# A change to a kernel

A Trainium2 kernel in raw Bass. Each change is traced through the code before it is run; then its result is given, and at the end why.

## The inputs

From the reference program:

~~~python
D_MODEL = 1024
BATCH = 1
SEQ = 512
DEPTH = 1
DEC_BATCH = 1
DEC_SEQ = 1024
PAST_LEN = 128
D_RNN = 1280
N_LRU_BLOCKS = 8
LRU_BLOCK = D_RNN // N_LRU_BLOCKS
LRU_C = 8.0
LRU_CONV_W = 4
LRU_CONV_PAD = (2, 1)
HEAD_DIM = 128
N_HEADS = D_MODEL // HEAD_DIM
N_KV_HEADS = 2
GROUP = N_HEADS // N_KV_HEADS
WINDOW = 128
BLOCK = 128
N_BUCKETS = 32
MAX_DISTANCE = 128
Q_DIM = N_HEADS * HEAD_DIM
KV_DIM = N_KV_HEADS * HEAD_DIM
D_FF = 3 * D_MODEL
FFN_CONV_W = 3
FFN_CONV_PAD = (1, 1)
ALPHA = (2.0 * DEPTH) ** 0.25
BETA = (8.0 * DEPTH) ** -0.25
LN_EPS = 1e-5
NEG_INF = -1e30
SPLIT_SIZES = (D_RNN, D_RNN, Q_DIM, KV_DIM, KV_DIM, D_MODEL, D_MODEL)
SPLIT_IDX = tuple(sum(SPLIT_SIZES[:i + 1]) for i in range(len(SPLIT_SIZES) - 1))
D_IN = sum(SPLIT_SIZES)
V_OFF = 2 * D_RNN + Q_DIM + KV_DIM
kernel_name = "hybrid_rglru_swa_encoder"
~~~

The reference program's inputs, by name, type and shape:

~~~text
x_prompt: float32 [1, 512, 1024]
x_sample: float32 [1, 1024, 1024]
rel_table: float32 [32, 8]
w_in: float32 [1, 1024, 6144]
b_in: float32 [1, 6144]
w_lru_conv: float32 [1, 4, 1280]
b_lru_conv: float32 [1, 1280]
w_rg_a: float32 [1, 2, 8, 160, 160]
b_rg_a: float32 [1, 2, 8, 160]
w_rg_x: float32 [1, 2, 8, 160, 160]
b_rg_x: float32 [1, 2, 8, 160]
lru_lambda: float32 [1, 2, 1280]
w_lru_out: float32 [1, 1280, 1024]
attn_sink: float32 [1, 8]
w_attn_out: float32 [1, 1024, 1024]
w_o: float32 [1, 1024, 1024]
b_o: float32 [1, 1024]
ln1_g: float32 [1, 1024]
ln1_b: float32 [1, 1024]
w_up: float32 [1, 1024, 6144]
b_up: float32 [1, 6144]
w_ffn_conv: float32 [1, 3, 6144]
b_ffn_conv: float32 [1, 6144]
w_down: float32 [1, 3072, 1024]
b_down: float32 [1, 1024]
ln2_g: float32 [1, 1024]
ln2_b: float32 [1, 1024]
~~~

## The kernel

This version passes the check below. Parts that the changes do not touch are left out, as marked.

~~~python
import math
from contextlib import ExitStack, contextmanager
import numpy as np
import concourse.bass as bass
from concourse import mybir
F32 = mybir.dt.float32
F32R = mybir.dt.float32r
ALU = mybir.AluOpType
ACT = mybir.ActivationFunctionType
P = 128
D_MODEL = 1024
KD = D_MODEL // P
D_RNN = 1280
BLOCKS = 8
# ... lines 15 to 17 left out
RT = BLOCKS + BLOCKS // HALF
HEADS = 8
KV = 2
GROUP = HEADS // KV
D_FF = 3 * D_MODEL
FT = D_FF // P
FG = 4
NG = FT // FG
CH = 512
# ... lines 27 to 34 left out
SEQS = (1024, 512)
NAMES = ("x_sample", "x_prompt")
TMAX = max(SEQS)
# ... lines 38 to 50 left out
MIX_AT = (LEAD, LEAD_AT[1] + LEAD)
# ... lines 52 to 65 left out
def first_slab(q, phase):
    return q * SLABS_SEQ + FIRST[phase]
# ... lines 68 to 103 left out
HALF_FT = FT // 2
PRODUCTS = ("A11.B11", "A12.B21", "S2.T2", "S1.T1", "S3.T3", "S4.B22", "A22.T4")
# ... lines 106 to 108 left out
STEPS = HALF_FT * len(PRODUCTS)
RING = 4
RAWS = 5
# ... lines 112 to 130 left out
T_GROUPS = HALF_FT * CH // T_COLS
# ... lines 132 to 138 left out
def kept_split(s):
    return s >= 2 * HALF_FT and s % 3 != 0
# ... lines 141 to 148 stand in the diff
def splits_kept(s, ring):
    return sum(1 for r in range(s + 1) if kept_split(r) and r % ring == s % ring)
SHORT_ROUNDS = [("W", s) for s in range(W_AHEAD)]
for _s in range(STEPS):
    if _s + W_AHEAD in RAW_STEPS:
        SHORT_ROUNDS.append(("W", _s + W_AHEAD))
    SHORT_ROUNDS.append(("H", _s))
SHORT_S_AT = {}
for _c in range(HALF_FT // CHUNK):
    SHORT_S_AT[4 + 2 * _c], SHORT_S_AT[10 + 4 * _c] = ("S1", _c), ("S2", _c)
    SHORT_S_AT[41 + 4 * _c], SHORT_S_AT[43 + 4 * _c] = ("S3", _c), ("S4", _c)
SHORT_S = [SHORT_S_AT[_s] for _s in sorted(SHORT_S_AT)]
def build(nc, A, out):
    ctx = ExitStack()
    with ctx:
        base = 16512
        spot = [base]
        def place(name, shape, dtype=F32, at=None):
            size = int(np.prod(shape[1:])) * 4
            if at is None:
                at = spot[0]
                spot[0] = at + (size + 127) // 128 * 128
                assert spot[0] <= 229344, (name, spot[0])
            return nc.alloc_sbuf_tensor_at(name, shape, dtype, offset=at)
# ... lines 173 to 186 left out
        turn = spot[0]
# ... lines 188 to 204 left out
        X = [wide, narrow]
# ... lines 206 to 276 left out
        h_short = [[place(f"hs{k}{c}", [P, CHUNK, SEQS[1]], at=a) for c, a in enumerate(z)] for k, z in enumerate((
            [at_x + 32 * 1024 + 8192 * c for c in range(3)],
# ... lines 279 to 284 stand in the diff
        part(at_h + (FG + 2) * TMAX * 4)
        down_row = place("down_row", [P, D_MODEL])
# ... lines 287 to 291 left out
        def half(q, slot, t):
# ... lines 293 to 317 left out
        acc_down = place("acc_down", [P, TMAX // P, D_MODEL], at=at_h)
# ... lines 319 to 347 left out
        y_dram = [scratch(f"y_dram{q}", (RT, P, T)) for q, T in enumerate(SEQS)]
# ... lines 349 to 351 left out
        z1_dram = scratch("z1_dram", (SEQS[0] // P, P, D_MODEL))
# ... lines 353 to 364 left out
        def of_each(name):
            return [sem(f"{name}_{q}") for q in range(len(SEQS))]
# ... lines 367 to 374 left out
        slab_done = sem("slab_done")
        cols_in = sem("cols_in")
        consts_in = sem("consts_in")
# ... lines 378 to 414 left out
        shift_ready = PerSeq("shift_ready")
        exp_done = PerSeq("exp_done")
        probs_ready = PerSeq("probs_ready")
# ... lines 418 to 424 left out
        y_head = PerSeq("y_head")
        y_split = PerSeq("y_split")
        at_in = PerSeq("at_in")
        y_in = [PerSeq(f"y_in{i}") for i in range(RT // 2)]
# ... lines 429 to 434 left out
        x_tok_in = [PerSeq(f"x_tok_in{i}") for i in range(4)]
# ... lines 436 to 456 left out
        out_stored = [sem(f"out_stored{i}") for i in range(2)]
# ... lines 458 to 476 left out
        class Reused:
            def __init__(self, s, before):
                self.sem, self.before = s, before
            def need(self, eng, value):
                eng.wait_ge(self.sem, self.before + value)
        blocks_all = KV * SEQS[0] // P
        raw_landed = [Reused(z[0], 16 * KD) for z in (*gate_loaded, *mix_stored)] + [Reused(y_in[4][0], 16)]
        t_made = Reused(q_ready[0], 2 * RT)
        t_in = [Reused(input_gated[0], RT), Reused(u_split[0], RT)]
        t_stored = [Reused(root_done[0], 2 * RT), Reused(raw_read[0], RT)]
        pair_in = [Reused(stack_moved[0], 48 * BLOCKS), Reused(rest_moved[0], 64 * (BLOCKS + 1)), Reused(y_stored[0], 16 * (RT + 1))]
        own_in = [Reused(rel_stored, 32), Reused(consts_in, 48), Reused(cols_in, 16)]
        h_summed = Reused(exp_done[0], blocks_all)
        w_kept = [Reused(w_saved[i], 16 * TOTAL[0][i]) for i in range(RING)]
        rest_in = [Reused(t_in[z].sem, t_in[z].before + 64 * t_uses(T_GROUPS, z)) for z in range(2)]
        rest_made = Reused(t_made.sem, t_made.before + T_GROUPS)
        rest_saved = [Reused(t_stored[z].sem, t_stored[z].before + 64 * t_uses(T_GROUPS, z)) for z in range(2)]
        short_raw_in = [Reused(y_in[i][1], 32) for i in range(RT // 2 - 1)] + [Reused(y_in[RT // 2 - 1][1], 16)]
        short_kept_in = [Reused(z[1], 0) for z in (*z_stored, *z_loaded)] + [Reused(z[1], 16 * KD) for z in (*gate_loaded, *mix_stored)]
        short_rounded = Reused(down_rounded, 2 * STEPS)
        short_w_split = Reused(sem("short_w_split"), 0)
        short_h_split = Reused(s_split, 4 * FAST)
        short_h_summed = Reused(form_added, 4 * FAST)
        short_used = Reused(step_used, STEPS)
# ... lines 501 to 508 left out
        class Order:
            def __init__(self, eng, s):
                self.eng, self.sem, self.count, self.turns = eng, s, 0, 0
            def __call__(self, ins):
                self.count += 1
                ins.then_inc(self.sem, 1)
                self.eng.wait_ge(self.sem, self.turns + self.count)
# ... lines 516 to 519 left out
            def need(self, value):
                self.eng.wait_ge(self.sem, value)
# ... lines 522 to 530 left out
        def end_phase(eng, number, wait=True):
            eng.drain().then_inc(phase_end, 1)
            if wait:
                eng.wait_ge(phase_end, 3 * number)
# ... lines 535 to 564 left out
        def group_free(eng, q, p):
            if p >= (2 + AHEAD if q else 2):
                last = proj_order[p - 2]
                if last[0] == "u":
                    eng.wait_ge(raw_read[q], channel_at[last[1:]] + 1)
                else:
                    eng.wait_ge(proj_evac[q], gelu_at[last] + 1)
# ... lines 572 to 607 left out
        def wait_pair_slots(eng, j):
            if isinstance(j, int) and j == 0:
                eng.wait_ge(back[0], 2 * KD)
                for i in range(2):
                    eng.wait_ge(z_stored[i][0], 16 * (KD // 2 + 4))
            elif isinstance(j, int) and j == 1:
                eng.wait_ge(slab_done, first_slab(0, "mlp") + 6)
            else:
                eng.wait_ge(form_used, 7 * j - 8)
        def kept_tile(name, k):
            return kept[name][k // CHUNK][:, k % CHUNK, :]
        def kept_landed(eng, name, c):
            if name == "A11" and c == 0:
                pair_in[0].need(eng, 48)
            elif name[1] == "2":
                pair_in[c].need(eng, 32 if c else 48)
            else:
                own_in[c].need(eng, 32 if name == "A12" and c else 16)
        def w_slot(s):
            return (W_early if s < RING else W_down)[s % RING]
        S_HOME = {"S1": "A21", "S2": "A11", "S3": "A21", "S4": "A12"}
        def h_source(s):
            name, k = product_of(s).split(".")[0], s % HALF_FT
            if s < RING:
# ... lines 632 to 639 left out
        def short_w_ready(eng, s):
            if kept_split(s):
                short_kept_in[s % W_RING].need(eng, 16 * splits_kept(s, W_RING))
            else:
                short_w_split.need(eng, raws_split(s))
        def out_sem(q, tt):
            return out_stored[0 if tt in (0, SEQS[q] // P - 1) else 1]
        def out_count(q):
            return 2 * (q + 1), sum(T // P - 2 for T in SEQS[:q + 1])
        Y_FILL = ({(6, 1): range(0, 2), (7, 0): range(2, 5), (7, 1): range(5, 8)},
                  {(3, 1): range(0, 4)})
# ... lines 651 to 656 stand in the diff
            return q * len(phases) + phases.index(phase) + 1
        def gate_banks(T):
# ... lines 659 to 661 left out
        def stack_rests(eng, q, T, h, jj):
            eng.wait_ge(u_split[q], channel_at[(h, REST_TILE)] + 1)
            rows = slice(REST * jj, REST * (jj + 1))
            for n, src in enumerate((ur_head, ur_tail, ur_head)):
                eng.dma_start(u_stack[REST * n:REST * (n + 1), 0:T].bitcast(F32), src[rows, 0:T].bitcast(F32)).then_inc(stack_moved[q], 16)
        def move_rest_gates(eng, q, T, h, jj):
            eng.wait_ge(gate_evac[q], 5 * (HALF * h + jj + 1) + gate_banks(T))
# ... lines 669 to 675 left out
        def store_y(eng, q, T, h, jj):
            tile, number = feature_tile(h, jj), 5 * h + jj
            eng.wait_ge(y_ready[q], number + 2)
            eng.dma_start(y_dram[q][tile, :, :], tau[number % 2][0][:, 0:T]).then_inc(y_stored[q], 16)
        with nc.Block() as block:
            @block.sync
            def _(sp):
# ... lines 683 to 689 left out
                def fetch(free, s, slot, width=D_MODEL):
                    sp.wait_ge(slab_done, free)
                    sp.dma_start(slabs[1][slot][:, :, 0:width].bitcast(F32), w_split[s, :, :, 0:width]).then_inc(w_landed[slot], 16)
                def stack_second(q, T, h):
                    sp.wait_ge(slab_done, first_slab(q, "lru") + slab_at[("gates", h, 0)] + 3)
# ... lines 695 to 727 left out
                def two_at_a_time(phase, array, width, width_ahead, between=lambda: None):
                    s0 = first_slab(0, phase)
                    for k in range(2):
                        load(s0 + k, k, array[k, :, :], width)
                        save(s0 + k - 2, k, width_ahead)
                        if phase == "attn" and order_lru[s0 + k - 2][0] == "gates":
                            sp.dma_start(gs_dram[blk, :, :], gs[:, :].bitcast(F32)).then_inc(gs_saved, 16)
                    between()
                    with sp.Fori(0, SLABS[phase] // 2 - 1) as i:
                        for k in range(2):
                            load(s0 + 2 * i + k + 2, k, array[2 * i + k + 2, :, :], width)
# ... lines 739 to 747 stand in the diff
                def load_quarters(j):
                    k, c, z = j // 2, T_COLS * (j % 2), T_SETS[j]
                    if t_uses(j, z):
                        t_stored[z].need(sp, 64 * t_uses(j, z))
                    for n, rows, at in (("B12", k, CH), ("B11", k, 0), ("B22", k + HALF_FT, CH), ("B21", k + HALF_FT, 0)):
# ... lines 753 to 759 left out
                for n in range(SLABS["attn"]):
# ... lines 761 to 765 left out
                    if j == 0:
                        sp.wait_ge(phase_end, 3 * end_of(0, "lru"))
                        sp.wait_ge(gs_saved, 16 * BLOCKS)
# ... lines 769 to 788 left out
                def store_normed(tt):
                    sp.wait_ge(normed[0], tt + 1)
                    sp.dma_start(z1_dram[tt, :, :], acc[:, tt, :]).then_inc(z_stored[tt // 4][0], 16)
# ... lines 792 to 840 left out
                def w_source(name, k):
                    if name[0] == "T":
                        return t_dram[name][k, :, :]
                    return A["w_down"][k + (HALF_FT if name[1] == "2" else 0), :, (CH if name[2] == "2" else 0):(2 * CH if name[2] == "2" else CH)]
                def load_w(s):
                    if s >= RAWS:
                        sp.wait_ge(step_split, 2 * (s - RAWS) + 2)
                    sp.dma_start(w_raw[s % RAWS][:, :], w_source(product_of(s).split(".")[1], s % HALF_FT)).then_inc(raw_landed[s % RAWS].sem, 16)
                def load_h(k):
                    sp.dma_start(H_down[k][:, 1, :].bitcast(F32), h_dram[k, :, 0:CH]).then_inc(h_landed[k][0], 16)
                def load_kept(name, c):
                    k0 = CHUNK * c + (HALF_FT if name[2] == "2" else 0)
                    at = 0 if name[1] == "1" else CH
                    if name[2] == "2" and k0 + CHUNK == FT:
                        sp.wait_ge(h_stored, 16 * FT)
                    landed_kept = pair_in if name[1] == "2" or (name, c) == ("A11", 0) else own_in
                    sp.dma_start(kept[name][c][:, :, :],
                                 h_dram[k0:k0 + CHUNK, :, at:at + CH].rearrange("k p t -> p k t")).then_inc(landed_kept[c].sem, 16)
                save_forms(FAST - 1, 1, up_slab(FT - 1, 0))
                store_h(FAST - 1)
                sp.wait_ge(form_added, 4 * FAST)
                for z in range(2):
                    t_stored[z].need(sp, 64 * t_uses(T_GROUPS, z))
                for s in range(RAWS):
# ... lines 865 to 872 left out
                sp.wait_ge(form_saved[1][0], FORM_BASE + 24 * FAST)
                load_h(3)
# ... lines 875 to 882 stand in the diff
                        sp.dma_start(f_dram[s - 2 * HALF_FT, :, :, :], w_slot(s)[:, :, :].bitcast(F32)).then_inc(w_kept[s % RING].sem, 16)
# ... lines 884 to 890 stand in the diff
                sp.wait_ge(plain_saved, 16 * 4 * PLAIN)
                for slot in range(4):
                    sp.wait_ge(w_saved[slot], 16 * TOTAL[0][slot])
                sp.wait_ge(wo_saved, 16 * 6)
                sp.wait_ge(gs_saved, 16 * BLOCKS)
                T = SEQS[1]
                last_gates = None
                sp.wait_ge(step_split, 2 * (first_step("A22.T4") + CHUNK))
                for n, (kind, h, jj) in enumerate(order_lru):
# ... lines 900 to 911 left out
                    if kind == "gates":
                        blk = HALF * h + jj
                        if blk:
                            sp.wait_ge(slab_done, last_gates + 3)
# ... lines 916 to 936 left out
                rest_load.update({("y_lru", 2 * i): 20 + i for i in range(2)})
                rest_save = {("attn", 9 + i): i for i in range(19)}
                rest_save.update({("y_lru", 0): 19, ("y_lru", 1): 20, ("y_lru", 4): 21})
                for phase, width in (("attn", D_MODEL), ("y_lru", SLAB), ("y_attn", D_MODEL)):
# ... lines 941 to 953 stand in the diff
                            sp.wait_ge(phase_end, 3 * end_of(1, "attn"))
                            fetch(free, FIRST["w_o"] + k, slot_of(1, "w_o", k))
                fetch(first_slab(1, "mlp") - SLABS["w_o"] - 4 + 3, FIRST["w_o"] + 6, slot_of(1, "w_o", 6))
                fetch(first_slab(1, "w_o") + 2, FIRST["w_o"] + 7, slot_of(1, "w_o", 7))
                s0 = first_slab(1, "mlp")
                for z, count in enumerate((12, 10)):
                    rest_saved[z].need(sp, 16 * count)
                def load_short_raw(s):
                    r = RAW_STEPS.index(s)
                    if r >= RAWS:
                        short_w_split.need(sp, r - RAWS + 1)
                    sp.dma_start(w_raw[r % RAWS][:, :], w_source(product_of(s).split(".")[1], s % HALF_FT)).then_inc(short_raw_in[r % RAWS].sem, 16)
                def load_short_kept(s):
                    short_used.need(sp, s - W_RING + 1)
                    sp.dma_start(W_short[s % W_RING][:, :, :].bitcast(F32), f_dram[s - 2 * HALF_FT, :, :, :]).then_inc(short_kept_in[s % W_RING].sem, 16)
                for n in range(2 * FT):
                    if n == 1:
                        sp.wait_ge(res_taken[1], T // P - 2)
                    if n == 2:
# ... lines 973 to 987 stand in the diff
                pool.sem_inc(split_done, 2)
                def split(s, slot, landed, width, saves):
                    pool.wait_ge(raw_in[slot], landed)
                    pool.wait_ge(slab_done, s + 1)
# ... lines 992 to 994 left out
                    order(pool.tensor_scalar(half(0, slot, 0)[:, 0:width], raw[slot][:, 0:width], 1.0, 1.0, ALU.mult, ALU.mult))
                    return pool.tensor_tensor(half(0, slot, 1)[:, 0:width], raw[slot][:, 0:width],
# ... lines 997 to 1006 left out
                if True:
# ... lines 1008 to 1036 left out
                    for n in range(SLABS["y_lru"]):
                        split(s0 + n, n % 2, landed(s0, n // 2, n % 2), SLAB,
                              use(0, "y_lru", n) - 1).then_inc(split_done, 1)
# ... lines 1040 to 1042 left out
                    for phase, width in (("y_attn", D_MODEL),):
                        s0 = first_slab(q, phase)
                        with order.loop(SLABS[phase] // 2, 2) as i:
                            for k in range(2):
                                split(s0 + 2 * i + k, k, landed(s0, i, k), width,
                                      use(0, phase, k) - 1 + i).then_inc(split_done, 1)
                                pool.wait_ge(split_done, s0 + 2 * i + k + 3)
                    s0 = first_slab(q, "w_o")
                    for k in range(KD):
                        pool.wait_ge(raw_in[k % 2], landed(s0, k // 2, 0))
                        if k < 2:
                            pool.wait_ge(slab_done, first_slab(q, "y_lru") + SLABS["y_lru"] + 2)
                        elif k < 6:
                            pool.wait_ge(slab_done, s0 + 2)
# ... lines 1057 to 1063 left out
                    def split_plain(p, k):
                        n = 2 * p + k
                        pool.wait_ge(raw_in[k], 16 * (RAW_UP + p + 1))
                        if n == 0:
                            pool.wait_ge(slab_done, s0 - SLABS["w_o"] + 3)
# ... lines 1069 to 1111 left out
            def _(pe):
                pe.sem_inc(slab_done, 2)
# ... lines 1114 to 1125 left out
                def slab_in(q, phase, n):
                    if q == 0:
                        pe.wait_ge(split_done, first_slab(q, phase) + n + 3)
                    else:
                        pe.wait_ge(w_landed[slot_of(q, phase, n)], 16 * use(q, phase, n))
# ... lines 1131 to 1134 left out
                def project(group, T, phase, n, nk=KD, rhs=x_rhs, ready=None):
                    slab_in(q, phase, n)
                    product(group, T, nk, slab_lhs(slot_of(q, phase, n)), rhs, ready).then_inc(slab_done, 1)
                for q, T in enumerate(SEQS):
# ... lines 1139 to 1217 left out
                    for kv in range(KV):
# ... lines 1219 to 1276 left out
                        def turn(n):
# ... lines 1278 to 1344 left out
                    nt = T // P
# ... lines 1346 to 1544 left out
                    if q + 1 < len(SEQS):
# ... lines 1546 to 1551 left out
                        pe.wait_ge(down_added[0], drained("A22.T4", 3))
                    else:
                        pe.wait_ge(down_added[q], short_drained("A22.T4", 1))
                    end_phase(pe, end_of(q, "mlp"), wait=False)
            @block.scalar
            def _(act):
# ... lines 1558 to 1569 left out
                def head_of_x(q, k):
                    act.wait_ge(x_landed[next(i for i in range(KD // 2) if k < X_PARTS[i + 1])], 16 * (q + 1))
                    A1(X[q][0][:, k, 0:SEQS[q]], x_in[q][:, k, 0:SEQS[q]], ACT.Copy).then_inc(x_head_done, 1)
                load_x(0)
                for q, T in enumerate(SEQS):
# ... lines 1575 to 1587 left out
                    def make_constants():
                        act.wait_ge(rel_mm, 1)
                        A1(rel_row[:, :], ps[0:HEADS, 7, :], ACT.Copy).then_inc(consts_made, 1)
# ... lines 1591 to 1595 left out
                    def take_projection(e, dst, func, b):
                        n = proj_at[e]
                        act.wait_ge(slab_done, s0 + slab_at[e] + 3)
                        A1(dst, psum(group_of(q, n), T), func, bias=b).then_inc(proj_evac[q], 1)
                    def take_channels(h, jj):
                        e, k = ("u", h, jj), HALF * h + jj
                        tile = feature_tile(h, jj)
                        act.wait_ge(slab_done, s0 + slab_at[e] + 3)
# ... lines 1604 to 1642 left out
                    if q:
                        act.wait_ge(out_stored[1], 16 * out_count(0)[1])
                    take("g", 0, 0)
                    for h in range(2):
                        for jj in range(HALF):
# ... lines 1648 to 1657 left out
                            act.wait_ge(slab_done, s0 + slab_at[("gates", h, jj)] + 3)
# ... lines 1659 to 1687 left out
                    def evict(kv, n):
                        g = 6 * kv + n
                        act.wait_ge(slab_done, first_slab(q, "attn") + KV_AT[kv] + n + 3)
# ... lines 1691 to 1716 left out
                    def mix_gate(m, slab, src):
                        act.wait_ge(slab_done, slab + 3)
# ... lines 1719 to 1724 left out
                        act.wait_ge(mix_taken[q], m + 1)
                        act.dma_start(gate_dram[q][m, :, :], mix_out[m % 2][:, 0:T]).then_inc(mix_stored[m % 2][q], 16)
# ... lines 1727 to 1733 stand in the diff
                        act.wait_ge(rel_stored, 32)
                        act.dma_start(bias[:, :, :], bass.AP(rel_dram.tensor, kv * GROUP * P * RELW + P - 1,
# ... lines 1736 to 1746 left out
                        def exps(n):
# ... lines 1748 to 1750 left out
                            act.wait_ge(shift_ready[q], blk + 1)
# ... lines 1752 to 1758 left out
                        def heads_of(n):
# ... lines 1760 to 1764 left out
                            for i in range(hi - lo):
                                act.wait_ge(probs_turned[q], before + i + 1)
                                A1(PTH[:, i, :], ps[:, 4 + i, :], ACT.Copy).then_inc(pt_head[q], 1)
                            if kv and n >= nb - 2:
                                heads_of_y(Y_SPLIT[q][1 if n == nb - 2 else 3])
                            for m in fills(n):
                                half = (m - MIX_AT[kv]) % per_block
# ... lines 1772 to 1776 left out
                            A1(AOH[blk % 3][:, :], ps[:, 7, :], ACT.Copy).then_inc(ao_head[q], 1)
# ... lines 1778 to 1832 left out
                    nt = T // P
                    TH = T // 2
                    def load_x_tok(tt):
                        act.dma_start(x_tok[tt % 4], A[f"x{q}"][tt * P:(tt + 1) * P, :]).then_inc(x_tok_in[tt % 4][q], 16)
                    for tt in range(4):
                        if tt % 2 == 0:
                            act.wait_ge(slab_done, s0 + 1 + tt // 2)
# ... lines 1840 to 1873 left out
                    def long_up():
                        def round_x(n, name, low):
                            A1(XT[n][0][:, :, :], low, ACT.Copy).then_inc(t_rounded, 1)
                        def plain_pair(p):
                            for k, dst in enumerate((lv_raw, lg_raw)):
                                act.wait_ge(slab_done, s0 + 2 * p + k + 3)
# ... lines 1880 to 1905 left out
                        def round_plain_form(j, side, n):
                            A1(forms[side][n][:, 0, :], weight_raw(n), ACT.Copy).then_inc(form_rounded, 1)
# ... lines 1908 to 1917 left out
                        def round_sum(j, side, n):
                            act.wait_ge(form_added, added_count(j, n))
                            A1(forms[side][n][:, 0, :], form_sum[side][n][:, :], ACT.Copy).then_inc(form_rounded, 1)
# ... lines 1921 to 1982 left out
                        act.wait_ge(slab_done, s0 + 6)
                        A1(x_form("T4", 0), x1b[:, half_k:KD, :], ACT.Copy).then_inc(t_rounded, 1)
# ... lines 1985 to 1999 left out
                        def round_step(s):
# ... lines 2001 to 2013 left out
                            A1(w_slot(s)[:, 0, :], w_raw[s % RAWS][:, :], ACT.Copy).then_inc(down_rounded, 1)
                            if s < RING:
                                act.wait_ge(h_landed[slot][0], H_BASE + 16)
                            elif name[0] == "S":
# ... lines 2018 to 2020 left out
                            A1(H_down[slot][:, 0, :], h_source(s), ACT.Copy).then_inc(down_rounded, 1)
                        pair_period(FAST - 1, 1, ahead=False, early=range(RING))
                        gate_centre(FT - 1)
                        gelu(FT - 1)
# ... lines 2025 to 2034 stand in the diff
                        act.wait_ge(t_rounded, 4)
                        act.wait_ge(h_ready, FT)
                        for s in range(6, X_LOADS):
                            round_step(s)
                            if s == 7:
                                load_row(l_down, "b_down", rows_in)
                            if s == 8:
# ... lines 2042 to 2051 stand in the diff
                                act.wait_ge(h_stored, 16 * FT)
                                load_row(l_b2, "ln2_b", affine_in)
                        return round_step
                    def short_up():
                        def evict(p, k):
                            act.wait_ge(slab_done, s0 + 2 * p + k + 3)
# ... lines 2058 to 2063 left out
                        def round_w(s):
# ... lines 2065 to 2068 left out
                            A1(W_short[s % W_RING][:, 0, :], w_raw[r % RAWS][:, :], ACT.Copy).then_inc(short_rounded.sem, 1)
                        def round_h(s):
# ... lines 2071 to 2075 left out
                            else:
                                act.wait_ge(h_made, k + 1 + HALF_FT * (name[2] == "2"))
                            A1(H_short[s % H_RING][:, 0, :], short_h(s), ACT.Copy).then_inc(short_rounded.sem, 1)
# ... lines 2079 to 2091 left out
                        for s in range(SHORT_EARLY, STEPS):
                            step(s)
                            if s == 12:
                                act.wait_ge(slab_done, s0 + 2 * FT + 2)
# ... lines 2096 to 2136 left out
                    if q + 1 == len(SEQS):
                        for k in range(2):
                            act.wait_ge(out_stored[k], 16 * out_count(q)[k])
# ... lines 2140 to 2144 left out
            def _(dve):
# ... lines 2146 to 2149 left out
                def tell(ins, s, value):
                    ins.then_inc(s, 1)
                    dve.wait_ge(s, value)
# ... lines 2153 to 2188 left out
                for q, T in enumerate(SEQS):
# ... lines 2190 to 2241 left out
                    def split_next():
                        dve.wait_ge(slab_done, s0 + slab_at[("gates", 1, 0)] + 3)
# ... lines 2244 to 2252 left out
                    for h in range(2):
                        for jj in range(HALF):
                            blk = HALF * h + jj
                            if blk < BLOCKS - 1 and blk != HALF:
                                dve.wait_ge(slab_done, s0 + slab_at[("gates", h, jj)] + 3)
# ... lines 2258 to 2286 left out
                        dve.sem_inc(s[q], n)
                    nb = T // P
# ... lines 2289 to 2295 stand in the diff
                            dve.wait_ge(v_turned[q], kv + 1)
                            vps = ps[:, TURN_BANK[kv]:TURN_BANK[kv] + T // CH, :].rearrange("p a b -> p (a b)")
# ... lines 2298 to 2378 left out
                    for m in range(KD):
                        dve.wait_ge(slab_done, s0 + m + 3)
# ... lines 2381 to 2387 left out
                    for m in range(KD):
                        mixed = gate_in[q][m % 2][:, 0:T]
                        dve.wait_ge(slab_done, s0 + m + 3)
# ... lines 2391 to 2412 left out
                    nt = T // P
                    TH = T // 2
                    def prepare(tt):
                        dve.wait_ge(x_tok_in[tt % 4][q], 16 * (tt // 4 + 1))
                        order(V.scalar_tensor_tensor(out=x_tok[tt % 4], in0=x_tok[tt % 4], scalar=ALPHA, in1=bo_row,
                                                     op0=ALU.mult, op1=ALU.add))
                    def add_residual(tt):
                        if tt < nt - 1:
                            dve.wait_ge(mixed_full[q], tt + 1)
                        else:
                            dve.wait_ge(slab_done, s0 + KD + 2)
# ... lines 2424 to 2492 left out
                        a11, a12, a21, a22 = (short_tile(z, c) for z in ("A11", "A12", "A21", "A22"))
# ... lines 2494 to 2509 left out
                    def short_drain(name, t):
                        i, half = {"A11.B11": (0, 0), "A12.B21": (0, 0), "S2.T2": (0, 1), "S1.T1": (1, 1), "S3.T3": (1, 1),
# ... lines 2512 to 2583 left out
                    def wait_sums(j):
# ... lines 2585 to 2587 left out
                        if isinstance(j, int) and j < 2:
                            dve.wait_ge(slab_done, s0 + 4)
# ... lines 2590 to 2593 left out
                            ins = V.tensor_tensor(total["S1"], weight_raw("A21"), weight_raw("A22"), ALU.add)
# ... lines 2595 to 2598 left out
                            ins = V.tensor_tensor(total["S2"], total["S1"], weight_raw("A11"), ALU.subtract)
# ... lines 2600 to 2666 left out
                    def split_step(s):
                        slot = s % RING
                        dve.wait_ge(down_rounded, 2 * s + 1)
                        V.tensor_tensor(w_slot(s)[:, 1, :], w_raw[s % RAWS][:, :], w_slot(s)[:, 0, :].bitcast(F32),
                                        ALU.subtract).then_inc(step_split, 1)
                        dve.wait_ge(down_rounded, 2 * s + 2)
                        V.tensor_tensor(H_down[slot][:, 1, :], h_source(s), H_down[slot][:, 0, :].bitcast(F32),
# ... lines 2674 to 2680 stand in the diff
                    def sum_h(name, j):
                        c = j // 2
                        a11, a12, a21, a22 = (kept[z][c][:, 2 * (j % 2):2 * (j % 2) + 2, :] for z in ("A11", "A12", "A21", "A22"))
                        if name == "S1":
                            kept_landed(dve, "A21", c)
                            ins = V.tensor_tensor(a21, a21, a22, ALU.add)
                        elif name == "S2":
                            kept_landed(dve, "A11", c)
                            dve.wait_ge(step_split, 2 * (first_step("A11.B11") + 2 * j + 2))
                            h_summed.need(dve, sums_made("S1", 2 * j))
                            ins = V.tensor_tensor(a11, a21, a11, ALU.subtract)
                        elif name == "S3":
                            dve.wait_ge(step_split, 2 * (first_step("S1.T1") + 2 * j + 2))
                            h_summed.need(dve, sums_made("S2", 2 * j))
                            ins = V.tensor_tensor(a21, a22, a11, ALU.subtract)
                        else:
                            dve.wait_ge(step_split, 2 * (first_step("A12.B21") + 2 * j + 2))
# ... lines 2698 to 2700 left out
                    QUARTER = {"A11.B11": (0, 0, None), "A12.B21": (0, 0, 0), "S1.T1": (4, 1, None), "S2.T2": (0, 1, None),
                               "S4.B22": (0, 1, 5), "S3.T3": (4, 1, 6), "A22.T4": (4, 0, 0)}
                    def drain(name, t):
                        first, half, total = QUARTER[name]
# ... lines 2705 to 2707 left out
                        else:
                            dve.wait_ge(step_used, first_step(name) + HALF_FT)
# ... lines 2710 to 2767 left out
                    def long_sum():
                        sum_at = {14: (0, 0), 15: (1, 0), 16: (2, 0), 17: (3, 0), 31: (0, 1), 33: (1, 1), 35: (2, 1), 37: (3, 1),
                                  36: (4, 1), 38: (5, 1), 39: (6, 1), 44: (7, 1), 62: (4, 0), 63: (5, 0), 64: (6, 0), 65: (7, 0)}
                        drain_at = {"A11.B11": (18, 20, 21, 22), "A12.B21": (30, 31, 32, 33), "S2.T2": (41, 42, 43, 45),
                                    "S1.T1": (52, 54, 56, 58), "S3.T3": (65, 66, 67, 68), "S4.B22": range(MEANS, MEANS + 4)}
                        for s in range(6, STEPS):
# ... lines 2774 to 2781 left out
                            for name, at in drain_at.items():
                                if s in at:
# ... lines 2784 to 2794 stand in the diff
                        if tt == 0:
                            dve.wait_ge(affine_in[q], 32)
                        if q == 0 and tt == nt - 1:
                            dve.wait_ge(out_stored[0], 16)
                        order(V.scalar_tensor_tensor(out=row, in0=sum_tile(q, tt), scalar=stat[:, 1:2], in1=(g2 if q else l_g2)[:, :], op0=ALU.add, op1=ALU.mult))
                        dve.wait_ge(std2[q], tt + 1)
                        order(V.reciprocal(stat[:, 3:4], stat[:, 2:3]))
                        tell(V.scalar_tensor_tensor(out=row, in0=row, scalar=stat[:, 3:4], in1=(b2 if q else l_b2)[:, :], op0=ALU.mult, op1=ALU.add),
                             out_ready[q], tt + 1)
# ... lines 2804 to 2806 left out
                    else:
# ... lines 2808 to 2823 left out
                        drain_at = {"A11.B11": (16, 17), "A12.B21": (28, 29), "S2.T2": (40, 42), "S1.T1": (52, 53),
                                    "S3.T3": (64, 65), "S4.B22": range(MEANS, MEANS + 2)}
                        for s in range(SHORT_EARLY, STEPS):
# ... lines 2827 to 2833 left out
                            if s == STEPS - 3:
                                write_out(0)
                            short_step(s)
                        write_out(1)
                    if q == 0:
# ... lines 2839 to 2845 stand in the diff
                            short_drain("A22.T4", t)
                            short_mean(2 + t)
                        for tt in range(2, nt):
                            write_out(tt)
# ... lines 2850 to 2928 left out
~~~

## The check

Each version is built for the chip and then run in the instruction-level simulator with its race detector on. The run must end, and the outputs must be finite and agree with the reference within bounds. A version can fail by a data race, a semaphore race, a deadlock, NaN or inf, wrong values, a read of memory that it has not written, or a refusal by the build. The simulator fills memory that was never written with NaN and refuses most reads of bytes that still belong to an earlier tile.

## Change 1, to the kernel above

~~~diff
--- before.py
+++ after.py
@@ -141,8 +141,9 @@
 RAW_STEPS = [s for s in range(STEPS) if not kept_split(s)]
 W_RING = 8
 H_RING = 6
-W_AHEAD = 4
-SHORT_EARLY = 4
+W_AHEAD = 2
+SHORT_EARLY = 6
+RAW_AHEAD = 6
 HT = SEQS[1] // 2
 def raws_split(s):
     return sum(1 for r in RAW_STEPS if r <= s)
@@ -279,6 +280,7 @@
             [at_x + 56 * 1024, turn + 16 * 1024, turn + 24 * 1024]))]
         H_short = [place(f"Hs{i}", [P, 2, HT], F32R, at=a) for i, a in enumerate((
             at_gs, at_gs + 2048, at_v + 2176, at_v + 6400, at_v + 10496, at_v + 14592))]
+        y_early = [place(f"y_early{k}", [P, SEQS[1]], at=turn + 10 * 1024 + 4096 * k) for k in range(BLOCKS)]
         rest = [place("rest0", [P, 2, CH], F32R, at=turn + 100 * 1024), place("rest1", [P, 2, 2 * CH], F32R, at=turn + 2048)]
         part(at_h + 3 * TMAX * 4)
         g1_row = place("g1_row", [P, D_MODEL])
@@ -651,6 +653,8 @@
         Y_SPLIT = ((range(0, 2), range(2, 5), range(5, 8), range(8, 8)), (range(0, 0), range(0, 0), range(0, 4), range(4, 8)))
         def y_tile(q, t, k, T):
             return X[q][t][:, k, 0:T] if k < BLOCKS else YR[q][t][:, k - BLOCKS, 0:T]
+        def y_source(q, k, T):
+            return y_early[k][:, :] if q and k < BLOCKS else y_tile(q, 1, k, T).bitcast(F32)
         def lru_group(q, m):
             return (1, 2)[m] if m < 2 and Y_FILL[q] else m % 2
         def end_of(q, phase):
@@ -739,9 +743,10 @@
                             save(s0 + 2 * i + k, k, width)
                 def load_y(q, T):
                     sp.wait_ge(y_stored[q], 16 * (RT + 1))
-                    sp.wait_ge(slab_done, first_slab(q, "y_lru") + 2)
+                    if q == 0:
+                        sp.wait_ge(slab_done, first_slab(q, "y_lru") + 2)
                     for k in range(BLOCKS):
-                        sp.dma_start(X[q][1][:, k, 0:T].bitcast(F32), y_dram[q][k, :, :]).then_inc(y_in[k // 2][q], 16)
+                        sp.dma_start(y_early[k][:, :] if q else X[q][1][:, k, 0:T].bitcast(F32), y_dram[q][k, :, :]).then_inc(y_in[k // 2][q], 16)
                     if q == 0:
                         sp.wait_ge(scores_full[q], GROUP * (T // P) * KV)
                     sp.dma_start(YR[q][1][:, :, 0:T].bitcast(F32), y_dram[q][BLOCKS:RT, :, :].rearrange("k p t -> p k t")).then_inc(y_in[4][q], 16)
@@ -875,8 +880,8 @@
                 store_h(FT - 2)
                 sp.wait_ge(form_used, 7 * FAST)
                 load_kept("A11", 1)
-                kept_at_step = {5: ("A11", 2), 8: ("A12", 0), 10: ("A12", 1), 12: ("A21", 0), 13: ("A22", 0), 14: ("A11", 0),
-                                15: ("A12", 2), 17: ("A21", 1), 18: ("A22", 1), 21: ("A21", 2), 22: ("A22", 2)}
+                kept_at_step = {5: ("A11", 2), 6: ("A12", 0), 7: ("A12", 1), 8: ("A22", 0), 9: ("A11", 0), 12: ("A21", 0),
+                                13: ("A12", 2), 15: ("A22", 1), 17: ("A21", 1), 20: ("A22", 2), 22: ("A21", 2)}
                 def keep_split(s):
                     if kept_split(s):
                         sp.wait_ge(step_split, 2 * s + 1)
@@ -884,7 +889,7 @@
                 for s in range(RAWS, STEPS):
                     load_w(s)
                     keep_split(s - RAWS)
-                    if s == 7:
+                    if s == 10:
                         store_h(FT - 1)
                     if s in kept_at_step:
                         load_kept(*kept_at_step[s])
@@ -941,13 +946,12 @@
                     for n in range(SLABS[phase]):
                         if (phase, n) == ("attn", 8):
                             sp.wait_ge(phase_end, 3 * end_of(1, "lru"))
+                            load_y(1, T)
                         if (phase, n) in rest_save:
                             save_rest(rest_save[phase, n])
                         if (phase, n) in rest_load:
                             load_rest(rest_load[phase, n])
                         free = first_slab(1, phase) + n - 4 + 3
-                        if (phase, n) == ("y_lru", 3):
-                            load_y(1, T)
                         fetch(free, FIRST[phase] + n, slot_of(1, phase, n), width)
                         if (phase, n) in WITH:
                             k = WITH.index((phase, n))
@@ -973,15 +977,21 @@
                         sp.wait_ge(res_taken[1], T // P)
                     free = 2 if 2 < n < 5 else 3 - SLABS["w_o"] if n < 5 else n - 5 + 3
                     fetch(s0 + free, FIRST["mlp"] + n, SLOT[n])
-                for k in range(2):
-                    sp.wait_ge(out_stored[k], 16 * out_count(0)[k])
+                    if n == 2 * FT - 6:
+                        for k in range(2):
+                            sp.wait_ge(out_stored[k], 16 * out_count(0)[k])
+                        for s in range(RAWS):
+                            load_short_raw(s)
                 for i in range(RING):
                     w_kept[i].need(sp, 16 * sum(1 for s in range(STEPS) if kept_split(s) and s % RING == i))
-                for s in range(STEPS):
+                for s in range(RAWS, 2 * HALF_FT):
+                    load_short_raw(s)
+                for s in range(2 * HALF_FT, STEPS):
+                    for r in (range(s, s + RAW_AHEAD + 1) if s == 2 * HALF_FT else (s + RAW_AHEAD,)):
+                        if r in RAW_STEPS:
+                            load_short_raw(r)
                     if kept_split(s):
                         load_short_kept(s)
-                    else:
-                        load_short_raw(s)
             @block.gpsimd
             def _(pool):
                 order = Order(pool, pool_step)
@@ -1727,7 +1737,9 @@
                     def heads_of_y(part):
                         for k in part:
                             act.wait_ge(y_in[k // 2][q], 32 if k < BLOCKS else 16)
-                            A1(y_tile(q, 0, k, T), y_tile(q, 1, k, T).bitcast(F32), ACT.Copy).then_inc(y_head[q], 1)
+                            if q:
+                                act.wait_ge(slab_done, first_slab(q, "y_lru") + 2)
+                            A1(y_tile(q, 0, k, T), y_source(q, k, T), ACT.Copy).then_inc(y_head[q], 1)
                     for kv in range(KV):
                         if kv:
                             act.wait_ge(scores_out[q], GROUP * nb * kv)
@@ -2025,10 +2037,12 @@
                         value_centre(FT - 1)
                         for s in (4, 5):
                             round_step(s)
-                        def load_normed(tt):
+                        def load_normed(tt, at):
                             if tt >= 4:
+                                act.wait_ge(x_tok_in[tt % 4][0], 16 * (nt // 4 + 2))
+                            elif at.start:
                                 act.wait_ge(x_tok_in[tt % 4][0], 16 * (nt // 4 + 1))
-                            act.dma_start(acc_down[:, tt, :], z1_dram[tt, :, :]).then_inc(x_tok_in[tt % 4][0], 16)
+                            act.dma_start(acc_down[:, tt, at], z1_dram[tt, :, at]).then_inc(x_tok_in[tt % 4][0], 16)
                         def load_row(dst, name, landed_rows):
                             act.dma_start(dst[:, :], A[name].partition_broadcast(P)).then_inc(landed_rows[0], 16)
                         act.wait_ge(form_used, 7 * FAST)
@@ -2042,10 +2056,12 @@
                                 load_row(l_g1, "ln1_g", rows_in)
                             if s == 6:
                                 load_row(l_b1, "ln1_b", rows_in)
-                            if 9 <= s < 13:
-                                load_normed(s - 9)
-                            if s in (20, 22, 24, 26):
-                                load_normed(s // 2 - 6)
+                            if 10 <= s < 14:
+                                load_normed(s - 10, slice(0, CH))
+                            if 20 <= s < 24:
+                                load_normed(s - 20, slice(CH, D_MODEL))
+                            if s in (25, 27, 29, 31):
+                                load_normed(4 + (s - 25) // 2, slice(0, D_MODEL))
                             if s == 40:
                                 load_row(l_g2, "ln2_g", affine_in)
                             if s == 42:
@@ -2289,7 +2305,7 @@
                     def tails_of_y(part):
                         for k in part:
                             dve.wait_ge(y_head[q], k + 1)
-                            tell(V.tensor_tensor(y_tile(q, 1, k, T), y_tile(q, 1, k, T).bitcast(F32),
+                            tell(V.tensor_tensor(y_tile(q, 1, k, T), y_source(q, k, T),
                                                  y_tile(q, 0, k, T).bitcast(F32), ALU.subtract), y_split[q], k + 1)
                     for kv in range(KV):
                         def split_values():
@@ -2674,7 +2690,7 @@
                                         ALU.subtract).then_inc(step_split, 1)
                     def start_long_sum(tt, half):
                         part_t = acc_down[:, tt, half * CH:(half + 1) * CH]
-                        dve.wait_ge(x_tok_in[tt % 4][0], 16 * (nt // 4 + tt // 4 + 1))
+                        dve.wait_ge(x_tok_in[tt % 4][0], 16 * (nt // 4 + (3 if tt >= 4 else half + 1)))
                         order(V.scalar_tensor_tensor(out=part_t, in0=part_t, scalar=ALPHA, in1=l_g1[:, half * CH:(half + 1) * CH],
                                                      op0=ALU.mult, op1=ALU.mult))
                         order(V.tensor_tensor(part_t, part_t, l_down[:, half * CH:(half + 1) * CH], ALU.add))
@@ -2784,11 +2800,9 @@
                                     drain(name, at.index(s))
                                     if name == "S4.B22":
                                         long_mean(at.index(s))
-                            if s in (STEPS - 3, STEPS - 1):
-                                write_out((s - STEPS + 3) // 2)
                             split_step(s)
-                        write_out(2)
-                        write_out(3)
+                        for tt in range(3):
+                            write_out(tt)
                     def write_out(tt):
                         stat = last_stat(q, tt)
                         row = out_row(q, tt)
@@ -2839,7 +2853,7 @@
                         for t in range(4):
                             drain("A22.T4", t)
                             long_mean(4 + t)
-                        for tt in range(4, nt):
+                        for tt in range(3, nt):
                             write_out(tt)
                     else:
                         for t in range(2):
~~~

### Trace

1. Hunks in order.
 - W_AHEAD 4→2, SHORT_EARLY 4→6, RAW_AHEAD=6: alters `SHORT_ROUNDS` and the loops over short steps.
 - `y_early`: eight [P,512] tiles at turn+10K+4096k.
 - `y_source`: picks `y_early` for q=1, k<8.
 - `load_y`: q=1 loses its slab_done wait and fills `y_early`; YR[1][1] is still filled directly.
 - `kept_at_step`: new order of the kept loads; semaphores `pair_in`, `own_in`.
 - `store_h(FT - 1)`: moves from s=7 to s=10.
 - `load_y(1, T)`: moves from (y_lru,3) to (attn,8).
 - Short raw loads: five issued at fetch n=42, the rest with lookahead; `w_raw`, `short_raw_in`, `short_kept_in`.
 - `heads_of_y`/`tails_of_y`: new source and one added slab_done wait.
 - `load_normed` and `start_long_sum`: halves of `acc_down`; `x_tok_in` counts.
 - `write_out` for q=0: moved after the loop; the later loop starts at 3.

2. Rings for the short steps. W_RING=8 and H_RING=6. Early steps 0..5 fill H slots 0..5, and W is rounded up to step 5+2=7, which is slot 7. The old pair was 4+4=8. Both rings are exactly filled and none is overrun. `short_rounded` positions come from `SHORT_ROUNDS`, which uses the same W_AHEAD. The bodies of the early steps are left out.

3. Short raw loads. HALF_FT=12, STEPS=84, and steps 0..23 are all raw. Steps 0..4 are issued at n=42. Steps 5..23 wait `short_w_split.need(sp, r - RAWS + 1)`, so r=5 waits 1.
 At s=24 the inner range is 24..30 and loads 24, 27, 30. Step 30 has index 26 and waits 22 splits, so step 21 is split. That needs no kept tile, so no cycle with kept 25 appears.
 Middle: s=60 loads 66 (index 38), waiting 34 splits, so step 51. End: s=77 asks for 83, which is kept; s=78 and later ask for 84 and up, not in RAW_STEPS. Each raw step is loaded once, in index order. What `w_raw` shares bytes with at n=42 is left out.

4. `y_early` and q=1's y. Tile k occupies 2048 bytes from turn+10240+4096k, the last ending at turn+40960. `rest1` is [P,2,1024] at turn+2048 and ends at turn+10240, so the two touch without overlapping. Other tenants of that area in the attention phase are left out.
 Every byte read was loaded: `y_in[k // 2]` still rises by 32 per pair, and `heads_of_y` waits 32.
 Can the copy overwrite X[1][0] while projections read it? `act.wait_ge(slab_done, first_slab(q, "y_lru") + 2)` puts it after all attention slabs. The tails write X[1][1] only after `y_head`, which follows that wait. YR[1][1] is now written before those slabs finish; its place is left out, so nothing is claimed there.

5. `x_tok_in` in the long sum. nt=8, so the four semaphores start at 32. First halves at s=10..13 bring 48; second halves at 20..23 wait `16 * (nt // 4 + 1)`=48 and bring 64; tiles 4..7 at s=25, 27, 29, 31 wait 64 and bring 80. DVE waits 48 for half 0, 64 for half 1, 80 for tt≥4. Each wait level has one possible set of increments because the issuer waits for the former level first. The counts agree.

6. Kept loads, chunk 0 and the pairs. CHUNK=4, chunks 0..2. `pair_in[0]` receives A22,0 (s=8), A11,0 (s=9), A21,0 (s=12), and every user waits 48. For c≥1, A21 and A22 share `pair_in[c]` and both wait 32. Order inside these groups does not matter, since each wait asks for the total. `own_in[0]` gets only A12,0. A12,2 at s=13 still follows `store_h(FT - 1)` at s=10, and it waits h_stored for 16*FT.

7. Kept loads on `own_in[1]` and `own_in[2]`. Here two loads share one semaphore but have different thresholds: `own_in[c].need(eng, 32 if name == "A12" and c else 16)`. A11,c waits 16, A12,c waits 32. Can A12,c be in flight while someone still waits 16 for A11,c?
 Take c=2. A11,2 is issued at s=5. A12,2 is issued at s=13, after `step_split` ≥ 2*(13-5)+2=18, so step 8 is split. Step 8 is the A11 product with k=8, the first in chunk 2, so its source had landed. That is ordered.

8. Now c=1. A11,1 is issued by `load_kept("A11", 1)` just before the loop. A12,1 was at s=10, where `load_w(10)` waits `step_split` ≥ 12: step 5 is split, hence step 4 (k=4, chunk 1) had already used A11,1. In the new dict A12,1 is at s=7, and `load_w(7)` waits only `step_split` ≥ 2*2+2=6, so step 2.
 Steps 0..3 read the staged H_down rows (`if s < RING`, `load_h`), not chunk 1. `keep_split(2)` does nothing, since step 2 is not kept. The s=5 and s=6 trips wait 2 and 4. No printed line between the two loads makes sync wait for A11,1 to land.

9. Does issue order on the sync queue close it? The Trainium skill's page on DMA says completion is not FIFO per issuing engine, that the 16 is the sum of separate engine increments, and that two DMAs in flight on one semaphore let a wait pass before the first has landed. So `own_in[1]` ≥ 16 may be met by, say, 9 increments of A11,1 and 7 of A12,1.
 The waiter exists in print: `sum_h` for S2 calls `kept_landed(dve, "A11", c)`. The ACT wait for step 4 lies in omitted lines, but whichever waiter is first, its 16 is no longer tied to A11,1.

10. A correction to the weight of step 9: DVE's S2 wait for c=1 comes after later steps are split, so A11,1 has probably landed by then. The exposed wait is the one before step 4's source is read. `kept_landed` is the only printed way to wait for A11 chunk 1, and its threshold is 16. The early splits of steps 0..2 come from the last pair period (`early=range(RING)`), so both loads can be issued almost together.

11. The same early load also reads h_dram[16:20]. `load_kept` waits h_stored only for the last chunk. Buffer reuse that might order it is left out, so this is only a possible data race.

12. `write_out` 0..2 then 3..7 covers every tile once, in order; `out_row` and the ACT counterpart are left out. The n=42 waits on out_stored concern q=0 outputs, whose production needs no q=1 fetch in print.

13. Weighing: the `own_in[1]` threshold is the one place where a printed count loses its ordering, met in the long down projection before the short sequence. The h_dram read and the hidden overlaps of `y_early` and `w_raw` rank below. The forecast is a semaphore race on `own_in[1]`, with A11,1 and A12,1 both able to satisfy the wait for 16.

Verdict before the run: it fails with a semaphore race (chance of passing: 27 in 100).

### Result

The version failed with a semaphore race.

~~~text
SemaphoreRace: Activation (I-16278) waits for semaphore $126 consts_in >= 64, which can be met by SP (I-1316) (incremented it to 64) and also by SP (I-1325) (incremented it to 80): on hardware the wait may pass after either.
~~~

## Trying a fix

Steps 7 to 10 found it: `consts_in` is `own_in[1]` with 48 before it, so Activation's 64 is A11,1's threshold; 80 adds A12,1 from trip 7. A12,1 must follow A11,1's landing. Trip 10 supplies that and keeps the other new places.

~~~diff
--- before.py
+++ after.py
@@ -881,5 +881,5 @@
                 sp.wait_ge(form_used, 7 * FAST)
                 load_kept("A11", 1)
-                kept_at_step = {5: ("A11", 2), 6: ("A12", 0), 7: ("A12", 1), 8: ("A22", 0), 9: ("A11", 0), 12: ("A21", 0),
+                kept_at_step = {5: ("A11", 2), 6: ("A12", 0), 8: ("A22", 0), 9: ("A11", 0), 10: ("A12", 1), 12: ("A21", 0),
                                 13: ("A12", 2), 15: ("A22", 1), 17: ("A21", 1), 20: ("A22", 2), 22: ("A21", 2)}
                 def keep_split(s):
~~~

At trip 10 `load_w` waits for `step_split` 12, so step 5 and with it step 4 are split, and A11,1 has landed before A12,1 is issued. A12,1 is first needed at step 16, and A11,2 and A12,2 keep the order of step 7. `store_h(FT - 1)` still comes first in that trip. The risk is a second fault behind this one, in the hidden overlaps of `y_early`, `w_raw` or the earlier A12,0 and A22,0 loads; the closed count weighs more. Chance of passing: 70 in 100.

The patched version deadlocked.

~~~text
DeadlockException: Deadlock detected!
simulate(): machine quiescent with 29 timeline(s) still parked — deadlock:
  core 0 I-14405: parked on DeviceAcquire { device: Engine { engine: PE, component: WAIT_STAGE }, role: OTHER, parts: DeviceParts { mask: 65535, mode: 0 } }
  core 0 I-14405: parked on SemWait { wait: SyncWait { sync_type: semaphore, id: 247, ant_name: Some("s_split"), wait_mode: sem_ge_imm, wait_value: Some(121), wait_reg: None }, receive_overhead_ns: 29 }
  core 0 I-14406: parked on DeviceAcquire { device: Engine { engine: PE, component: WAIT_STAGE }, role: OTHER, parts: DeviceParts { mask: 65535, mode: 0 } }
  core 0 I-14407: parked on DeviceAcquire { device: Engine { engine: PE, component: WAIT_STAGE }, role: OTHER, parts: DeviceParts { mask: 65535, mode: 0 } }
[cut]
~~~

### A second try, on top of the first

The race on `consts_in` no longer shows; likely another fault that it hid now stops the run. PE is parked on `s_split` >= 121; the list is cut. `short_h_split` is `s_split` after 4 * FAST. With FAST likely 22, 121 is 88 + 33: the `short_h_split` of short step 32. `SHORT_S_AT` puts S1 chunk 0 at step 4. The change raised `SHORT_EARLY` to 6, so `range(SHORT_EARLY, STEPS)` never visits 4, and the early steps likely make no sums. Five sums then exist where S2 chunk 2, needed from step 32, is sixth in `SHORT_S`. A repair has to put every sum at a visited step, in the same order: S1 at 6, 7, 8, clear of S2 at 10, 14, 18. This keeps `SHORT_EARLY`.

~~~diff
--- before.py
+++ after.py
@@ -157,5 +157,5 @@
 SHORT_S_AT = {}
 for _c in range(HALF_FT // CHUNK):
-    SHORT_S_AT[4 + 2 * _c], SHORT_S_AT[10 + 4 * _c] = ("S1", _c), ("S2", _c)
+    SHORT_S_AT[SHORT_EARLY + _c], SHORT_S_AT[10 + 4 * _c] = ("S1", _c), ("S2", _c)
     SHORT_S_AT[41 + 4 * _c], SHORT_S_AT[43 + 4 * _c] = ("S3", _c), ("S4", _c)
 SHORT_S = [SHORT_S_AT[_s] for _s in sorted(SHORT_S_AT)]
~~~

All twelve sums now fall in the visited range, and `SHORT_S` keeps its order, so the sixth count arrives at step 18, before step 32 needs it. S1 writes the home of A21, which no product reads directly, and each S1 chunk still precedes its S2 chunk. The risk is that the left-out early code treats sums otherwise, or that a later short step or the output order hides another fault. The match of 33 with step 32 weighs for the repair. Chance of passing: 77 in 100.

The patched version passed the check.

The pass bears out both patches together, though it was not run on a chip. FAST = 22, short waits that count the sums by their place in `SHORT_S`, and early steps that make no sums remain guesses at left-out lines, which the pass fits but does not show. Both faults are cured without added waits. Given up are A12 chunk 1's early load and S1's two-step spacing. The literal `10 + 4 * _c` would collide with S1 at `SHORT_EARLY` = 8.

## Why change 1 failed

The first rule is the Trainium skill's DMA page: engines finish independently, so two DMAs in flight on one semaphore can fill a count before the first has landed. Before the change, the wait in `load_w(10)` kept the loads apart; on a chip the early load could leave stale A11 rows to be read (not run).

The second rule: a count taken from a position in `SHORT_S` stands for its sum only if its step and the steps of all sums before it are visited; here, with one missed, five sums existed where the sixth count was waited for.

The trace in hindsight. Steps 8 and 9 decided the first fault. Steps 9 and 10 put the exposed wait on Activation before step 4; the message confirms the engine, while the step rests on left-out lines.

Step 2 checked the rings but did not ask what becomes of key 4 in `SHORT_S_AT` when `SHORT_EARLY` is 6. The first patched run deadlocked in a way that fits this miss, and moving S1 past the early steps let the check pass. Step 13 therefore weighed too narrowly: the `own_in[1]` threshold was not the only printed count that the change disturbed.

Step 11's h_dram question concerned A12 chunk 1 at s=7. The patched version issues it at s=10, so its pass says nothing of that earlier place.

To carry over. When a change moves a DMA earlier in a schedule, list every other DMA on its semaphore and check that each lower wait has passed, or that the DMAs it counts have landed, before the moved DMA is issued; issue order on one queue does not separate their increments. When a loop's start moves, check that every table keyed by its step still has all its keys visited.
